# A change to a kernel

A Trainium2 kernel in raw Bass. Each change is traced through the code before it is run; then its result is given, and at the end why.

## The inputs

From the reference program:

~~~python
D_MODEL = 1024
BATCH = 1
SEQ = 256
DEPTH = 2
POOL_WINDOWS = (2, 4, 8, 16)
POOL_GROUP = 128
POOL_WIDTH = POOL_GROUP * len(POOL_WINDOWS)
ATTN_HEADS = 8
HEAD_DIM = 64
ATTN_WIDTH = ATTN_HEADS * HEAD_DIM
MOBA_BLOCK = 256
MOBA_TOPK = 3
Q_CHUNK = 64
RNN_BLOCKS = 10
RNN_BLOCK = 128
RNN_WIDTH = RNN_BLOCKS * RNN_BLOCK
RNN_CONV = 4
RG_C = 8.0
D_FF = 2816
FFN_CONV = 3
EPS = 1e-6
NEG_INF = -1e30
N_EVEN = (DEPTH + 1) // 2
N_ODD = DEPTH // 2
N_MIXERS = 2
N_SSD_LAYERS = (DEPTH + N_MIXERS - 1) // N_MIXERS
N_MLA_LAYERS = DEPTH // N_MIXERS
N_SUBLAYERS = 3
FFN_RES_WEIGHT = 0.5
NORM_EPS = 1e-6
SSD_EXPAND = 2
D_INNER = SSD_EXPAND * D_MODEL
SSD_HEAD_DIM = 64
SSD_HEADS = D_INNER // SSD_HEAD_DIM
SSD_GROUPS = 8
SSD_HEADS_PER_GROUP = SSD_HEADS // SSD_GROUPS
SSD_STATE = 128
SSD_CONV = 5
SSD_CHUNK = 128
SSD_CONV_CH = D_INNER + 2 * SSD_GROUPS * SSD_STATE
SSD_IN = D_INNER + SSD_CONV_CH + 2 * SSD_HEADS
SSD_NORM_GROUP = D_INNER // SSD_GROUPS
MLA_HEADS = 16
def setup_inputs(seed=0):
    out = dict(first_inputs(seed))
    for name, value in second_inputs(seed + 1).items():
        if name != "x":
            out[name + "_2"] = value
    return out
def setup_inputs(seed=0):
    import zlib
    import numpy as np
    out = dict(_drawn_inputs(seed))
    spreads = {}
    factors = {'pa_q_gain': 4.872,
     'pa_k_gain': 5.288,
     'rg_conv_b': 2.82,
     'rg_b_a': 8.0,
     'rg_b_x': 8.0,
     'ffn_conv_b': 4.939,
     'ssd_conv_b_2': 7.462,
     'ssd_d_2': 8.0,
     'ssd_norm_g_2': 3.054,
     'mla_q_norm_g_2': 8.0,
     'mla_kv_norm_g_2': 7.453,
     'mla_q_head_g_2': 8.0,
     'mla_k_head_g_2': 8.0}
    for name, (base, spread) in spreads.items():
        noise = np.random.default_rng([zlib.crc32(name.encode()), seed]).standard_normal(out[name].shape)
        drawn = base * np.exp(spread * noise) if base else spread * noise
        out[name] = jnp.asarray(drawn.astype(out[name].dtype))
    for name, factor in factors.items():
        out[name] = (out[name] * factor).astype(out[name].dtype)
    return out
~~~

## The kernel

This version passes the check below. Parts that the changes do not touch are left out, as marked.

~~~python
from contextlib import ExitStack
import numpy as np
import concourse.bass as bass
from concourse import mybir
F32 = mybir.dt.float32
F32R = mybir.dt.float32r
I32 = mybir.dt.int32
BF16 = mybir.dt.bfloat16
ALU = mybir.AluOpType
ACT = mybir.ActivationFunctionType
AX = mybir.AxisListType
P = 128
T = 256
# ... lines 14 to 65 left out
for _name, _s in [("nmix0", 8), ("nmix1", 8), ("nffn0", 8), ("nffn1", 8), ("pool_scale", 4),
# ... lines 67 to 71 left out
                  ("snorm", 16), ("mqn", 3), ("mkn", 2), ("mk_nope", 1), ("mk_rope", 1), ("mq_even", 2),
# ... lines 73 to 143 left out
def build(nc, x, slabs, par, con, tab, small, cvec, pos, wmod, out):
    with ExitStack() as ctx:
# ... lines 146 to 161 left out
        A1 = sb("A1", [P, 16, T])
        a2_at = (nc.sbuf_base + 31) // 32 * 32
        A2 = sb("A2", [P, 16, T])
        S = sb("S", [P, 4096])
        PAR = sb("PAR", [P, NPAR])
        CN = sb("CN", [P, NCON])
        modw = sb("modw", [P, MODW, D])
        cond = sb("cond", [P, D])
        posi = sb("posi", [P, T], I32)
        MOD = sb("MOD", [P, 2 * 72])
        MG = sb("MG", [P, 2 * 24])
        GT = sb("GT", [P, 2 * 24])
        R = sb("R", [P, 2 * T])
        c4 = sb("c4", [P, 4 * RNN])
        tiny = sb("tiny", [P, 256])
        zero = sb("zero", [1, P], BF16)
        CS = sb("CS", [P, T])
        CSQ = sb("CSQ", [P, 2, T])
        acr = sb("acr", [P, 3 * P], F32R)
        cols = sb("cols", [P, 4, 64])
        identr = sb("identr", [P, P], F32R)
        selr = sb("selr", [P, 64], F32R)
        pick = sb("pick", [P, 16], F32R)
        maskr = sb("maskr", [P, 2 * P], F32R)
        XG = over("XG", [P, KD, T], F32, hl_at)
        XGS = over("XGS", [P, KD, T + 2], F32, hl_at)
        TAIL = 12 * T * 4
        GG = over("GG", [P, RNN, T], F32, hh_at + TAIL)
        IX = over("IX", [P, RNN, T], F32, hl_at + TAIL)
        TH = over("TH", [P, RNN, T], F32, hl_at)
        XS = over("XS", [P, 16, T], F32, hh_at)
        XST = over("XST", [P, 16, 2, P], F32, hl_at)
        EX2 = [over(f"EX{k}", [P, 2, 6, P], F32, at + 16 * T * 4) for k, at in enumerate((hh_at, hl_at))]
        QH = over("QH", [P, MLA_H, T], F32, hh_at)
        KH = over("KH", [P, MLA_H, T], F32, hl_at)
        LAST_TANH, HALVES = S[:, 3584:4096], tiny[:, 240:252]
        MT = [S[:, at:at + 512] for at in (1024, 1536, 2560, 3072)]
        MT2 = [S[:, at:at + 1024].rearrange("p (h c) -> p h c", h=2) for at in (1024, 2560)]
        SW = A2[:, 0:12, :].rearrange("p a (b c) -> p (a b) c", c=P)
        INV = A2[:, 12:16, :]
        DIST = A1[:, 8:10, :].rearrange("p a t -> p (a t)")
        VT1 = A1[:, 10:14, :].rearrange("p (k a) t -> p k (a t)", k=2)
        VT2 = A2[:, 0:8, :].rearrange("p (k a) t -> p k (a t)", k=2)
        KR = A2[:, 9, :]
        LHL = HHL[:, :, 16:21, :]
        LH, LL = HH[:, 16:21, :], HL[:, 16:21, :]
        KPART, KVAR = A2[:, 10, :], A2[:, 11, :]
        KSPLIT = over("KSPLIT", [P, T], F32R, a2_at + 12 * T * 4)
        QSUM = A1[:, 6, :]
        PAD = 16
        UP = over("UP", [P, 3, 4, PAD + T], F32, hh_at)
        QKF = A1[:, 14, :]
        SLOPE = over("SLOPE", [P, HEADS1, P], F32R, hh_at + 14 * T * 4)
        DISTR = over("DISTR", [P, 2 * T], F32R, hh_at + 18 * T * 4)
        psum = ctx.enter_context(nc.psum_tensor("psum", [P, 8, 512], F32))
        bank = [psum[:, b, :] for b in range(8)]
        names = """par_loaded con_loaded ident_loaded slab_begun second_begun late_loaded hi_ready lo_ready slab_used even_evacuated odd_evacuated
            x_ready h_ready pair_summed lows_summed lows_added resid_ready squares_ready squares_folded sum_ready
            norm_ready xg_ready xg_early raw_kept shift_kept raw_made row_kept diag_ready spread_ready scaled_ready xh_ready lin_ready gelu_ready
            half_kept gate_made hidden_made hh_made first_queries vec_steps act_steps pool_steps identr_ready cond_ready cond_loaded
            mod_used mod_ready zero_ready angle_ready table_ready decay_z
            decay_u decay_l c4_ready qk_kept qk_sum qk_root qk_factor qk_spread qk_ready vt_ready
            pooled pool_mixed slopes_made dist_rounded cat_hi scores_ready shift_ready exp_ready prob_ready
            turn_ready turned_ready head_ready ri_ready it_ready ix_ready rg_exp
# ... lines 226 to 232 stand in the diff
        x_loaded = [sem(f"x_loaded{k}") for k in range(4)]
        raw_loaded = [sem(f"raw_loaded{k}") for k in range(RAW)]
        mod_loaded = [sem(f"mod_loaded{k}") for k in range(MODW)]
        evacuated = (q["even_evacuated"], q["odd_evacuated"])
        block = ctx.enter_context(nc.Block())
        def col(name, k=0, i=None, step=0):
            if name == "nmix0":
                return CN[:, CON["first_gain"] + k:CON["first_gain"] + k + 1]
            at = COL[name] + k
            return PAR[:, at:at + 1] if i is None else PAR[:, bass.ds(i * step + at, 1)]
        def col_span(name, w, k=0):
            return PAR[:, COL[name] + k:COL[name] + k + w]
        def con_mat(name, w=P):
            return CN[:, CON[name]:CON[name] + w]
        ident, ones = con_mat("ident"), con_mat("ones")
        def head_window(i):
            at = CON["head_rows"] + 2 - 2 * (i // 4)
            return CN[:, at:at + 32]
        def up_count(name, s):
            return evacuated[s % 2], (EV0, OD0)[s % 2][name] + s // 2 + 1
        def group_bank(g):
            at = T + 2 * max(g - 5, 0)
            return bank[2 if g < 5 else 3][:, at:at + 2]
        def spread_bank(g):
            b = (3, 2, 0, 1, 2, 0, 1, 2)[g]
            return bank[b][:, T:2 * T] if g < 2 else bank[b][:, 0:T]
        def ssd_count(s):
            return (q["conv_kept"], SSD_CONV[s] + 1) if s in SSD_CONV else (q["gate_kept"], SSD_GATE[s] + 1)
        @block.sync
        def _(sp):
            front = CON["pair64"]
            sp.dma_start(CN[:, 0:front], con[:, 0:front]).then_inc(q["ident_loaded"], 16)
            for k in range(4):
                sp.dma_start(X[:, 2 * k:2 * k + 2, :], x[:, 2 * k:2 * k + 2, :]).then_inc(x_loaded[k], 16)
            sp.dma_start(raw[:, 0, 0:HALF], slabs[0][:, 0:HALF]).then_inc(q["slab_begun"], 16)
            sp.dma_start(raw[:, 0, HALF:], slabs[0][:, HALF:]).then_inc(raw_loaded[0], 16)
            sp.dma_start(raw[:, 1, 0:HALF], slabs[1][:, 0:HALF]).then_inc(q["second_begun"], 16)
            sp.dma_start(raw[:, 1, HALF:], slabs[1][:, HALF:]).then_inc(raw_loaded[1], 16)
            sp.dma_start(PAR[:, :], par[:, :]).then_inc(q["par_loaded"], 16)
            sp.dma_start(CN[:, front:], con[:, front:]).then_inc(q["con_loaded"], 16)
            def load(k, n):
                if n - RAW in FIRST:
                    sp.wait_ge(q["slab_used"], n - RAW + 1)
                else:
                    sp.wait_ge(q["lo_ready"], 2 * (SPLITS[n - RAW] + 1))
                sp.dma_start(raw[:, k, :], slabs[n]).then_inc(raw_loaded[k], 16)
            for n in range(2, RAW):
                sp.dma_start(raw[:, n, :], slabs[n]).then_inc(raw_loaded[n], 16)
            done, loaded = units_after(), MODW
            for n in range(RAW, NSLABS):
                if n == N0["f0_up"]:
                    for k in range(MODW):
                        sp.dma_start(modw[:, k, :], wmod[k]).then_inc(mod_loaded[k], 16)
                while loaded < min(MODS, done[n - RAW] + MODW):
                    k = loaded % MODW
                    sp.wait_ge(q["mod_used"], loaded - MODW + 1)
                    sp.dma_start(modw[:, k, :], wmod[loaded]).then_inc(mod_loaded[k], 16)
                    loaded += 1
                load(n % RAW, n)
            assert loaded == MODS
            for m, w in ((0, 2), (2, 2), (4, 2), (6, 1), (7, 1)):
                sp.wait_ge(q["resid_ready"], RESID["g11_down"] + m + w)
                sp.dma_start(out[:, m:m + w, :], X[:, m:m + w, :]).then_inc(q["out_stored"], 16)
            sp.wait_ge(q["out_stored"], 80)
        @block.tensor
        def _(pe):
# ... lines 299 to 858 left out
            def latent_sums():
                pe.wait_ge(q["lat_kept"], 3)
# ... lines 861 to 868 left out
                pe.wait_ge(q["pe_scaled"], 1)
# ... lines 870 to 872 left out
                mm(bank[3][:, T:2 * T], CN[64:96, CON["ones"]:CON["ones"] + P], S[64:96, 9 * T:10 * T],
                   start=False, stop=True, skip_group_check=True).then_inc(q["lat_sum"], 1)
            def rope():
                pe.wait_ge(q["lat_root"], 1)
                pe.wait_ge(q["lat_row"], 1)
                mm(bank[3][:, 0:T], con_mat("rope_sum"), A1[:, 5, :], start=True,
                   stop=True).then_inc(q["rope_summed"], 1)
# ... lines 880 to 897 left out
            for s in range(4):
# ... lines 899 to 901 left out
                if s == 2:
                    pe.wait_ge(q["x_ready"], 84)
                    pe.wait_ge(q["lat_kept"], 2)
                    pe.wait_ge(q["lat_root"], 1)
# ... lines 906 to 1038 left out
        def _(act):
# ... lines 1040 to 1068 left out
            def norm(stage, gain=None, layer=0, shift=None, bank_of_sums=3, then=None):
# ... lines 1070 to 1078 left out
                def scaled(kt):
                    if shift is None:
                        f(XG[:, kt, :], X[:, kt, :], ACT.Copy,
                          scale=col(gain, kt)).then_inc(q["xg_ready"], 5 if k == 0 and kt == 7 else 1)
                    else:
                        f(XGS[:, kt, 0:T], X[:, kt, :], ACT.Copy,
                          scale=MG[:, at // 3 + kt:at // 3 + kt + 1]).then_inc(q["xg_ready"], 1)
                for m, w in ((0, 2), (2, 2), (4, 2), (6, 1), (7, 1)):
# ... lines 1087 to 1090 left out
                    f(S[:, m * T:(m + w) * T], X[:, m:m + w, :].rearrange("p a t -> p (a t)"),
                      ACT.Square).then_inc(q["squares_ready"], w)
# ... lines 1093 to 1097 left out
                def root():
                    act.wait_ge(q["sum_ready"], k + 1)
                    f(tiny[:, 52:54], bank[bank_of_sums][:, 0:2 * WIDE:WIDE], ACT.Sqrt, scale=1.0 / D,
# ... lines 1101 to 1136 left out
            def conv_ffn(stage, layer):
                def pair(p, i=None):
                    b = p % 2
                    for side in range(2):
# ... lines 1141 to 1150 left out
                        for m in range(2):
                            k = 2 * p + m + 22 * side
                            last = f(S[:, b * 1024 + side * 512 + m * T:b * 1024 + side * 512 + (m + 1) * T],
                                     source[:, m * T:(m + 1) * T], ACT.Identity,
                                     scale=col(f"fconv{layer}", 88 + k, i, 4),
                                     bias=col(f"fconvb{layer}", k, i, 4))
# ... lines 1157 to 1204 left out
            def attention(done, heads, scale, scores, first, also, begun=None, first_keys=T, values=None, last=None):
                depth = 3 if begun is None else 5
                def exps(h):
# ... lines 1208 to 1211 left out
                    for j in range(2):
                        at, seen = h % 4 * 512 + j * T, T if j else first_keys
                        last = f(S[:, at:at + seen], scores(h, j)[:, 0:seen], ACT.Exp, scale=scale(h, j),
# ... lines 1215 to 1244 left out
            for s in range(8):
# ... lines 1246 to 1254 left out
                if s < 4:
                    f(S[:, s * 512:(s + 1) * 512], b[:, :], ACT.Square).then_inc(q["qk_kept"], 1)
                    f(A1[:, 2 * s:2 * s + 2, :], b[:, :].rearrange("p (a t) -> p a t", a=2), ACT.Copy,
                      scale=col("q_gain" if s < 2 else "k_gain")).then_inc(evacuated[s % 2], 1)
# ... lines 1259 to 1267 left out
                if s == 4:
                    act.wait_ge(q["qk_sum"], 1)
                    f(QKF, bank[6][:, 0:T], ACT.Sqrt, scale=1.0 / HD1,
# ... lines 1271 to 1276 left out
            def pool_tiles(h):
                if h == 6:
                    act.wait_ge(q["pool_mixed"], 1)
                    for g in range(4):
                        f(XH[:, g, :], bank[6 + g // 2][:, g % 2 * T:(g % 2 + 1) * T], ACT.Copy,
                          scale=col("pool_scale", g)).then_inc(q["cat_hi"], 1)
# ... lines 1283 to 1289 left out
            def softplus_1():
                f(tiny[:, 20:30], col_span("lam", 10), ACT.Abs).then_inc(q["act_steps"], 1)
                act.wait_ge(q["act_steps"], 1)
                f(tiny[:, 20:30], tiny[:, 20:30], ACT.Exp, scale=-1.0).then_inc(q["decay_z"], 1)
                f(tiny[:, 50:51], col("a_log"), ACT.Exp).then_inc(q["decay_z"], 1)
# ... lines 1295 to 1299 left out
            def gate_tanhs(t):
                act.wait_ge(q["ri_ready"], t + 1)
                f(A1[:, t, :], bank[4 + t % 4][:, 0:T], ACT.Tanh, scale=0.5,
                  bias=c4[:, 2 * RNN + t:2 * RNN + t + 1])
                f(IX[:, t, :], bank[4 + t % 4][:, T:2 * T], ACT.Tanh, scale=0.5,
                  bias=c4[:, 3 * RNN + t:3 * RNN + t + 1]).then_inc(q["it_ready"], 1)
            def decays(u):
                for t in (2 * u, 2 * u + 1):
                    f(TH[:, t, :], A1[:, t, :], ACT.Tanh, scale=c4[:, t:t + 1],
                      bias=c4[:, t:t + 1]).then_inc(q["act_steps"], 1)
                for t in (2 * u, 2 * u + 1):
                    act.wait_ge(q["act_steps"], 1 + t + 1)
                    f(A1[:, t, :], A1[:, t, :], ACT.Exp, scale=c4[:, RNN + t:RNN + t + 1],
                      bias=c4[:, RNN + t:RNN + t + 1]).then_inc(q["rg_exp"], 1)
            act.wait_ge(q["c4_ready"], 1)
            for s in range(RNN):
# ... lines 1316 to 1325 left out
                if s < 5:
                    for m in range(2):
                        t = 2 * s + m
                        last = f(S[:, t * T:(t + 1) * T], source[:, m * T:(m + 1) * T], ACT.Identity,
                                 scale=col("rconv", 30 + t), bias=col("rconvb", t))
# ... lines 1331 to 1400 left out
            for s in range(25):
# ... lines 1402 to 1418 left out
                if s in SSD_CONV:
# ... lines 1420 to 1422 left out
                    for m in range(2):
                        k = 2 * SSD_TILES[c] + m
                        last = f(S[:, c % 2 * 512 + m * T:c % 2 * 512 + (m + 1) * T], b[:, m * T:(m + 1) * T],
                                 ACT.Identity, scale=col("sconv", 64 + k), bias=col("sconvb", k))
# ... lines 1427 to 1429 left out
                elif s == 24:
                    f(LAST_TANH, b[:, :], ACT.Tanh, scale=0.5)
                    f(A1[:, 14:16, :], b.rearrange("p (a t) -> p a t", a=2), ACT.Copy,
                      scale=0.5).then_inc(q["gate_kept"], 1)
# ... lines 1434 to 1440 left out
                if s == 17:
# ... lines 1442 to 1444 left out
                    f(S[0:64, 2304:2560], S[0:64, 2304:2560], ACT.Exp, scale=-1.0).then_inc(q["dt_z"], 1)
# ... lines 1446 to 1449 left out
                    f(S[0:64, 2816:3072], S[0:64, 3072:3328], ACT.Ln).then_inc(q["dt_ln"], 1)
                if s in (12, 13, 15, 16):
                    r = 2 * (12, 13, 15, 16).index(s)
                    keep_turned(r)
                    keep_turned(r + 1)
                if s == 18:
                    ssd_silu(15)
            def group_squares(g):
                act.wait_ge(q["yz_ready"], 2 * g + 2)
                f(S[:, g % 2 * 512:(g % 2 + 1) * 512].rearrange("p (a t) -> p a t", a=2),
                  A1[:, 2 * g:2 * g + 2, :], ACT.Square).then_inc(q["ysq_ready"], 1)
            def round_y(g):
                act.wait_ge(q["yn_ready"], g + 1)
                f(HH[:, 2 * g:2 * g + 2, :], A1[:, 2 * g:2 * g + 2, :], ACT.Copy).then_inc(q["yh_ready"], 1)
            def diagonals(k):
                act.wait_ge(q["yroot_ready"], k + 1)
                for g in (2 * k, 2 * k + 1):
                    for j in range(2):
                        last = f(A2[:, g, j * P:(j + 1) * P], ident, ACT.Copy,
                                 scale=tiny[:, 96 + 2 * g + j:97 + 2 * g + j])
                    last.then_inc(q["ydiag_ready"], 1)
            for h in range(4, SSD_H):
                exps(h)
                if h % 4 == 0 and h >= 8:
                    group_squares((h - 8) // 4)
                if h == 19:
                    diagonals(0)
                if h == 28:
                    round_y(0)
            split_hi(N0["ssd_out"] + 1)
            diagonals(1)
            group_squares(SSD_G - 2)
            round_y(1)
            group_squares(SSD_G - 1)
            diagonals(2)
            round_y(2)
            for g in range(2, SSD_G - 1):
                split_hi(N0["ssd_out"] + g)
                if g == 4:
                    diagonals(3)
                round_y(g + 1)
            split_hi(N0["ssd_out"] + 7)
            split_hi(N0["ssd_out"] + 8)
            act.wait_ge(q["mod_ready"], 3)
            norm("g01_up", None, 0, 48, then=ACT.Silu)
            gated_ffn("g01_up")
            down_stage("g01_down")
            act.wait_ge(q["mod_ready"], 4)
            norm("g10_up", None, 1, 0, then=ACT.Silu)
            gated_ffn("g10_up")
            down_stage("g10_down")
            act.wait_ge(q["mod_ready"], 5)
            norm("mla_in", None, 1, 24)
            for s in range(3):
                n = N0["mla_in"] + s
                if s != 1:
                    split_hi(n + 2)
                act.wait_ge(q["slab_used"], n + 1)
                b = bank[n % 4]
                if s == 0:
                    shifts_kept(0)
                    split_hi(n + 3)
                    b = S[:, 2560:3072]
                    shifted(b)
# ... lines 1514 to 1520 stand in the diff
                f(tiny[:, 116:118], bank[1][:, 0:2], ACT.Sqrt, scale=1.0 / 384, bias=tiny[:, 59:60])
                f(tiny[:, 118:120], bank[1][:, 2:4], ACT.Sqrt, scale=1.0 / 256, bias=tiny[:, 59:60])
                act.wait_ge(q["lat_row"], 1)
                f(R[:, 0:T], bank[3][:, 0:T], ACT.Sqrt, scale=1.0 / 256,
                  bias=tiny[:, 59:60]).then_inc(q["lat_root"], 1)
            def rope_rows(odd):
                if odd == 0:
                    act.wait_ge(q["rope_kept"], 1)
                rows = slice(0, 64) if odd else slice(64, P)
                f(KH[rows, odd:MLA_H:2, :],
                  KR[rows, :].rearrange("p (a t) -> p a t", a=1).to_broadcast([64, MLA_H // 2, T]),
                  ACT.Copy).then_inc(q["rope_laid"], 1)
            for u in range(8):
                n = N0["mla_uq"] + u // 2
                if u % 2 == 0:
                    split_hi(n + 2)
                    act.wait_ge(q["first_queries"], u // 2 + 1)
                else:
                    act.wait_ge(q["slab_used"], n + 1)
                if u >= 2:
                    act.wait_ge(q["mq_sum"], u - 1)
                f(S[:, u % 2 * 512:u % 2 * 512 + 512], bank[(4, 5, 6, 0, 1, 2, 4, 5)[u]][:, :],
                  ACT.Square).then_inc(q["mq_kept"], 1)
                if u == 1:
                    latent_roots()
                if u in (4, 5):
                    rope_rows(u - 4)
            def copy_keys(u):
                src = bank[(6, 0, 1, 2)[u]].rearrange("p (a t) -> p a t", a=2)
                for odd in range(2):
                    rows = slice(64 * odd, 64 * odd + 64)
                    last = f(KH[rows, 4 * u + odd:4 * u + odd + 3:2, :], src[rows], ACT.Copy,
                             scale=col("mk_nope")[rows])
                last.then_inc(q["mk_copied"], 1)
            for u in range(4):
                if u < 3:
                    act.wait_ge(q["mk_made"], u + 1)
                else:
                    act.wait_ge(q["slab_used"], N0["mla_ukv"] + 1)
                f(S[:, 2048 + u * 512:2560 + u * 512], bank[(6, 0, 1, 2)[u]][:, :],
                  ACT.Square).then_inc(q["mk_kept"], 1)
            copy_keys(3)
            act.wait_ge(q["mk_var"], 1)
            f(KVAR, KVAR, ACT.Sqrt).then_inc(q["mk_root"], 1)
            act.wait_ge(q["mq_var"], 1)
            f(tiny[:, 160:192], tiny[:, 128:160], ACT.Sqrt, bias=tiny[:, 59:60]).then_inc(q["mq_root"], 1)
            f(tiny[:, 61:62], tiny[:, 60:61], ACT.Exp)
            copy_keys(1)
            copy_keys(2)
            for r in range(4):
                if r < 3:
                    act.wait_ge(q["mv_made"], r + 1)
                else:
                    act.wait_ge(q["slab_used"], N0["mla_ukv"] + 2)
                f(VT2[:, r % 2, r // 2 * 512:(r // 2 + 1) * 512], bank[3 + r][:, :], ACT.Copy,
                  scale=tiny[:, 122 + r % 2:123 + r % 2]).then_inc(q["mv_kept"], 1)
            def next_slab(h):
                if h in (9, 11):
                    split_hi(N0["mla_out"] + (h - 9) // 2)
            score_banks = (0, 1, 6)
            attention(HEADS1, MLA_H, lambda h, j: tiny[:, 160 + 2 * h + j:161 + 2 * h + j],
                      lambda h, j: bank[score_banks[h % 3]][:, j * T:(j + 1) * T], 0, next_slab)
            for s in range(3):
                split_hi(N0["mla_out"] + s + 2)
            act.wait_ge(q["mod_ready"], 6)
# ... lines 1586 to 1589 left out
        def _(dve):
# ... lines 1591 to 1694 left out
            def norm(stage, gain=None, shift=None):
# ... lines 1696 to 1715 left out
                for kt in range(KD):
                    g = col(gain, kt) if shift is None else MG[:, gain + kt:gain + kt + 1]
# ... lines 1718 to 1727 left out
            def modulation(count):
                for n in range(units[0], min(units[0] + count, MODS)):
# ... lines 1730 to 1733 left out
                    v.tensor_tensor_reduce(out=w, in0=w, in1=cond[:, :], scale=1.0, scalar=0.0, op0=ALU.mult,
# ... lines 1735 to 1753 left out
            def conv_ffn(stage, layer, gelus):
                def pair(p, i=None):
                    b = p % 2
                    for side in range(2):
# ... lines 1758 to 1767 left out
                        for tap in (1, 2):
                            for m in range(2):
# ... lines 1770 to 1774 left out
                                last = stt(out=z, in0=source[:, m * T:(m + 1) * T - tap],
                                           scalar=col(f"fconv{layer}", (2 - tap) * 44 + k, i, 4), in1=z,
# ... lines 1777 to 1826 left out
            def attention(done, heads, banks, first, also, scale=None, first_keys=T):
                depth = 3
                def maxima(h):
# ... lines 1830 to 1833 left out
                    if scale is None:
                        stt(out=t[:, 2:4], in0=t[:, 0:2], scalar=-1.0, in1=tiny[:, 160 + 2 * h:162 + 2 * h],
                            op0=ALU.mult, op1=ALU.mult).then_inc(q["shift_ready"], 1)
                    else:
                        v.tensor_scalar(t[:, 2:4], t[:, 0:2], -scale, None, ALU.mult).then_inc(q["shift_ready"], 1)
# ... lines 1839 to 1842 left out
                def normalise(h):
                    t = tiny[:, h % 4 * 8:h % 4 * 8 + 8]
                    dve.wait_ge(q["exp_ready"], done + h + 1)
                    step.link(v.reciprocal(t[:, 6:8], t[:, 4:6]))
                    for j in range(2):
                        at, seen = h % 4 * 512 + j * T, T if j else first_keys
                        last = v.tensor_scalar(S[:, at:at + seen], S[:, at:at + seen], t[:, 6 + j:7 + j], None,
                                               ALU.mult)
                    last.then_inc(q["prob_ready"], 1)
                if also is None:
                    return maxima, normalise, low_pair
# ... lines 1854 to 1856 left out
                for h in range(heads):
                    if h + depth - 1 < heads:
                        maxima(h + depth - 1)
                    normalise(h)
                    also(h)
                    if h % 2 == 0 and 4 <= h < heads - 1:
                        low_pair(h // 2 - 2, h // 2 - 2)
                return low_pair
            cats = [0]
            def log1p_rest(z, u, lg, tmp, y, out_):
                step.link(v.tensor_scalar(tmp, u, 1.0, None, ALU.is_equal))
                step.link(stt(out=u, in0=u, scalar=-1.0, in1=tmp, op0=ALU.add, op1=ALU.add))
                step.link(v.reciprocal(u, u))
                step.link(v.tensor_tensor(lg, lg, u, ALU.mult))
                step.link(v.tensor_tensor(lg, lg, tmp, ALU.add))
                step.link(v.tensor_tensor(lg, lg, z, ALU.mult))
                return stt(out=out_, in0=y, scalar=0.0, in1=lg, op0=ALU.max, op1=ALU.add)
            v.memset(tiny[:, 60:61], 1.0)
            v.memset(tiny[:, 59:60], EPS)
            v.memset(zero[:, :], 0.0).then_inc(q["zero_ready"], 1)
            dve.wait_ge(q["ident_loaded"], 16)
            for kt in range(2, 6):
                dve.wait_ge(x_loaded[kt // 2], 16)
                v.tensor_scalar(XG[:, kt, :], X[:, kt, :], col("nmix0", kt), None, ALU.mult).then_inc(q["xg_early"], 1)
            norm("pa_in", "nmix0")
            dve.wait_ge(q["slab_used"], 1)
            unscaled(S[:, 2560:3072], two(bank[0])).then_inc(q["raw_kept"], 1)
            dve.wait_ge(q["par_loaded"], 16)
            def scale_pair(s):
                dve.wait_ge(q["qk_kept"], 4)
                dve.wait_ge(q["qk_spread"], s + 1)
                pair = A1[:, 2 * PAIRS[s]:2 * PAIRS[s] + 2, :]
                v.tensor_tensor(pair, pair, two(bank[PAIR_BANKS[s]][:, :]), ALU.mult).then_inc(q["qk_ready"], 1)
            for s in range(6):
                if s == 5:
                    scale_pair(0)
                    scale_pair(1)
                split_lo(s + 2)
                if s == 1:
                    dve.wait_ge(q["con_loaded"], 16)
                    v.tensor_copy(identr[:, :], ident)
                    v.tensor_copy(selr[:, :], con_mat("select", 64))
                    rows = ident.rearrange("p (g a c h) -> p a c g h", g=4, a=2, c=8)
                    v.tensor_tensor(pick[:, :].rearrange("p (c g h) -> p c g h", c=2, g=4), rows[:, 0, 0:2],
                                    rows[:, 1, 0:2], ALU.add)
                    v.tensor_copy(maskr[:, :], CN[:, CON["mask_f"]:CON["mask_f"] + 2 * P]).then_inc(q["identr_ready"], 1)
                    for h in range(HEADS1):
                        last = v.tensor_scalar(SLOPE[:, h, :], ident, 2.0 ** -(h + 1) * HD1 ** 0.5, None, ALU.mult)
                    last.then_inc(q["slopes_made"], 1)
                if s == 3:
                    dve.wait_ge(q["late_loaded"], 16 * 4)
                    v.tensor_copy(DISTR[:, :], DIST).then_inc(q["dist_rounded"], 1)
                if s == 4:
                    dve.wait_ge(q["qk_root"], 1)
                    v.reciprocal(QKF, QKF).then_inc(q["qk_factor"], 1)
            scale_pair(2)
            scale_pair(3)
            maxima, normalise, low_pair = attention(0, HEADS1, (6, 7, 0, 1), 4, None, HD1 ** -0.5, P)
            maxima(0)
            maxima(1)
            normalise(0)
            normalise(1)
            maxima(2)
            maxima(3)
            split_lo(8)
            normalise(2)
            normalise(3)
# ... lines 1924 to 1931 stand in the diff
            low_pair(1, 1)
            normalise(7)
            for g in range(4):
                dve.wait_ge(q["cat_hi"], g // 2 * 2 + 4)
                stt(out=XL[:, g, :], in0=bank[6 + g // 2][:, g % 2 * T:(g % 2 + 1) * T], scalar=col("pool_scale", g),
                    in1=XH[:, g, :].bitcast(F32), op0=ALU.mult, op1=ALU.subtract).then_inc(q["x_ready"], 1)
            low_pair(2, 6)
            split_lo(9)
            low_pair(3, 7)
            cats[0] = 1
            residual("pa_out")
            norm("f0_up", "nffn0")
            conv_ffn("f0_up", 0, 0)
            z, u, lg = tiny[:, 20:30], tiny[:, 30:40], tiny[:, 40:50]
            def softplus_1():
                dve.wait_ge(q["decay_z"], 2)
                v.tensor_scalar(u, z, 1.0, None, ALU.add).then_inc(q["decay_u"], 1)
            def softplus_2():
                dve.wait_ge(q["decay_l"], 1)
                step.link(v.tensor_scalar(c4[:, 30:40], col_span("lam", 10), -1.0, None, ALU.mult))
                step.link(log1p_rest(z, u, lg, c4[:, 0:10], c4[:, 30:40], c4[:, 20:30]))
                v.tensor_scalar(c4[:, 10:20], c4[:, 20:30], -4.0, None, ALU.mult)
                step.link(v.tensor_scalar(c4[:, 0:10], c4[:, 20:30], 4.0, None, ALU.mult))
                v.tensor_scalar(c4[:, 20:30], col_span("rba", 10), 0.5, None, ALU.mult)
                v.tensor_scalar(c4[:, 30:40], col_span("rbx", 10), 0.5, None, ALU.mult).then_inc(q["c4_ready"], 1)
            down_stage("f0_down", {3: softplus_1, 4: softplus_2}, mods=MODS_PER["f0_down"])
            residual("f0_down")
            norm("rg_in", "nmix1")
            def tiles(ap, u):
                return ap[:, 2 * u:2 * u + 2, :]
            def state_inputs(u):
                dve.wait_ge(q["it_ready"], 2 * u + 2)
                step.link(v.tensor_scalar(tiles(IX, u), tiles(IX, u), 0.5, 0.5, ALU.mult, ALU.add))
                v.tensor_tensor(tiles(IX, u), tiles(IX, u), two(S[:, u * 512:(u + 1) * 512]), ALU.mult)
                sq = S[:, 2560 + u % 2 * 512:3072 + u % 2 * 512]
                dve.wait_ge(q["rg_exp"], 2 * u + 2)
                step.link(v.tensor_tensor(two(sq), tiles(A1, u), tiles(A1, u), ALU.mult))
                stt(out=tiles(TH, u), in0=two(sq), scalar=1.0, in1=tiles(TH, u), op0=ALU.add,
                    op1=ALU.mult).then_inc(q["rg_arg"], 1)
            for s in range(8):
                n = N0["rg_in"] + s
                if s == 7:
                    state_inputs(4)
                split_lo(n + 2)
                source = bank[n % 4]
                if s == 0:
                    source = S[:, 3584:4096]
                    dve.wait_ge(q["slab_used"], n + 1)
                    unscaled(source, two(bank[n % 4])).then_inc(q["raw_kept"], 1)
                    dve.wait_ge(q["raw_kept"], norms[0])
                if s < 5:
                    dve.wait_ge(q["lin_ready"], LIN["rg_in"] + s + 1)
                    marks = [0, 0]
                    for tap in (1, 2, 3):
                        for m in range(2):
                            t = 2 * s + m
                            zt = S[:, t * T + tap:(t + 1) * T]
                            if tap > 1:
                                step.wait(marks[m])
                            last = stt(out=zt, in0=source[:, m * T:(m + 1) * T - tap],
                                       scalar=col("rconv", (3 - tap) * 10 + t), in1=zt, op0=ALU.mult, op1=ALU.add)
                            if tap < 3:
                                marks[m] = step.put(last)
                    last.then_inc(evacuated[s % 2], 1)
                if 3 <= s <= 6:
# ... lines 1997 to 2031 left out
            def angles_1():
                step.link(v.tensor_copy(CS[:, :], posi[:, :]))
                step.link(v.tensor_scalar(CS[:, :], CS[:, :], col("inv_freq"), None, ALU.mult))
# ... lines 2035 to 2042 left out
            def rope_table():
                dve.wait_ge(q["table_ready"], 1)
                step.link(v.tensor_scalar(CS[:, :], CS[:, :], con_mat("sign", 1), None, ALU.mult))
                for b, name in ((0, "mq_even"), (1, "mq_odd")):
                    last = v.tensor_scalar(CSQ[:, b, :], CS[:, :], col(name), col(name, 1), ALU.mult, ALU.add)
                step.link(last)
                step.link(v.tensor_scalar(CS[:, :], CS[:, :], col("mk_rope"), None, ALU.mult))
# ... lines 2050 to 2052 left out
            for s in range(25):
# ... lines 2054 to 2062 left out
                if s in SSD_CONV:
# ... lines 2064 to 2066 left out
                    for k, d in ((0, 2), (1, 1), (3, -1), (4, -2)):
                        for m in range(2):
# ... lines 2069 to 2076 left out
                            last = stt(out=zt, in0=src, scalar=col("sconv", 32 * k + 2 * SSD_TILES[c] + m), in1=zt,
# ... lines 2078 to 2108 left out
            def gate_y(pair):
# ... lines 2110 to 2119 left out
                step.link(stt(out=t, in0=XS[:, pair, :], scalar=col("skip", pair),
                              in1=bank[2 + pair % 2][:, 0:T], op0=ALU.mult, op1=ALU.add))
                v.tensor_tensor(A1[:, pair, :], A1[:, pair, :], t, ALU.mult).then_inc(q["yz_ready"], 1)
            def scale_group(g):
                dve.wait_ge(q["yspread_ready"], g + 1)
                for k in (2 * g, 2 * g + 1):
                    last = stt(out=A1[:, k, :], in0=A1[:, k, :], scalar=col("snorm", k), in1=spread_bank(g),
                               op0=ALU.mult, op1=ALU.mult)
                last.then_inc(q["yn_ready"], 1)
            def group_rest(g):
                dve.wait_ge(q["yh_ready"], g + 1)
                v.tensor_tensor(HL[:, 2 * g:2 * g + 2, :], A1[:, 2 * g:2 * g + 2, :],
                                HH[:, 2 * g:2 * g + 2, :].bitcast(F32), ALU.subtract).then_inc(q["h_ready"], 1)
            dve.wait_ge(q["cols_ready"], 1)
            for pair in range(16):
                E, g, h = EX2[pair % 2], pair // 2, 2 * pair + 1
                dve.wait_ge(q["decay_made"], h + 1)
                step.link(v.tensor_tensor(E[:, :, 0:4:3, :], E[:, :, 0:4:3, :], E[:, :, 4:6, :], ALU.add))
                if pair % 2 == 0:
                    dve.wait_ge(q["cb_ready"], g + 1)
                if pair >= 2:
                    dve.wait_ge(q["y_ready"], pair - 1)
                v.tensor_tensor(MT2[pair % 2], E[:, :, 0:4, :].rearrange("p h b t -> p h (b t)"),
                                bank[g % 2].rearrange("p (a c) -> p a c", a=1).to_broadcast([P, 2, 512]),
                                ALU.mult).then_inc(q["mt_ready"], 2)
                if 1 <= pair < 15:
                    gate_y(pair - 1)
                if pair == 0:
                    split_lo(N0["ssd_out"])
                if pair == 3:
                    dve.wait_ge(*ssd_count(24))
                    step.link(stt(out=A1[:, 14:16, :], in0=two(LAST_TANH), scalar=1.0, in1=A1[:, 14:16, :],
                                  op0=ALU.add, op1=ALU.mult))
                if pair == 14:
                    group_rest(0)
            gate_y(14)
            scale_group(1)
            group_rest(1)
            gate_y(15)
            split_lo(N0["ssd_out"] + 1)
            scale_group(2)
            for g in range(2, SSD_G - 1):
                split_lo(N0["ssd_out"] + g)
                group_rest(g)
                scale_group(g + 1)
                if g == 3:
                    dve.wait_ge(q["ysum_ready"], 8)
                    v.tensor_copy(tiny[:, 76:80], bank[3][:, T + 2:T + 6]).then_inc(q["ysum_kept"], 1)
                if g >= 5:
                    modulation(MODS_PER["ssd_out"])
            split_lo(N0["ssd_out"] + 7)
            group_rest(7)
            residual("ssd_out", 8)
            norm("g01_up", 16, 48)
            gated_ffn("g01_up", mods=MODS_PER["g01_up"])
            down_stage("g01_down", mods=MODS_PER["g01_down"])
            residual("g01_down", 16)
            norm("g10_up", 24, 72)
            gated_ffn("g10_up", mods=MODS_PER["g10_up"])
            down_stage("g10_down", mods=MODS_PER["g10_down"])
            residual("g10_down", 24)
            norm("mla_in", 32, 96)
            for s in range(3):
                n = N0["mla_in"] + s
                if s != 1:
                    split_lo(n + 2)
                source = bank[n % 4]
                if s == 0:
                    source = S[:, 2560:3072]
                    dve.wait_ge(q["shift_kept"], 2)
                    unscaled(source, psum[:, 0:2, 0:T]).then_inc(q["raw_kept"], 1)
# ... lines 2191 to 2199 stand in the diff
                    else:
                        v.tensor_tensor(A1[:, 5, :], src, CS[:, :], ALU.mult).then_inc(q["pe_scaled"], 1)
            def latent_rows():
                dve.wait_ge(q["lat_sum"], 1)
                step.link(v.tensor_scalar(KPART, bank[3][:, T:2 * T], 1.0 / (96 * 256), EPS / 256,
                                          ALU.mult, ALU.add))
                stt(out=KPART, in0=bank[3][:, 0:T], scalar=256 * EPS, in1=KPART, op0=ALU.add,
                    op1=ALU.mult).then_inc(q["lat_row"], 1)
            def latent_factors():
                dve.wait_ge(q["lat_root"], 1)
                step.link(v.reciprocal(tiny[:, 120:124], tiny[:, 116:120]))
                step.link(stt(out=tiny[:, 124:128], in0=tiny[:, 120:124], scalar=1.0 / 96, in1=tiny[:, 120:124],
                              op0=ALU.mult, op1=ALU.mult))
                dve.wait_ge(q["rope_summed"], 1)
                v.tensor_tensor(KR, bank[3][:, 0:T], R[:, 0:T], ALU.mult).then_inc(q["rope_kept"], 1)
            for u in range(8):
                n = N0["mla_uq"] + u // 2
                if u % 2 == 0:
                    split_lo(n + 2)
                dve.wait_ge(q["mq_kept"], u + 1)
                v.tensor_tensor(QH[:, 2 * u:2 * u + 2, :], two(bank[(4, 5, 6, 0, 1, 2, 4, 5)[u]][:, :]), CSQ[:, :, :],
                                ALU.mult).then_inc(q["mq_ready"], 1)
                if u == 0:
                    v.memset(bank[7][:, 0:T], 0.0).then_inc(q["mq_cleared"], 1)
                if u == 1:
                    latent_rows()
                if u == 3:
                    latent_factors()
            def per_head(at, n):
                return tiny[:, at:at + 2].rearrange("p (a t) -> p a t", a=1).to_broadcast([P, n, 2])
            def heads_of(ap, n):
                return ap.rearrange("p (a t) -> p a t", a=n)
            raw_q, fac_q = tiny[:, 128:160], tiny[:, 160:192]
            dve.wait_ge(q["mk_kept"], 1)
            for odd in range(2):
                rows = slice(64 * odd, 64 * odd + 64)
                last = v.tensor_scalar(KH[rows, odd:odd + 3:2, :], two(bank[6][rows, :]), col("mk_nope")[rows], None,
                                       ALU.mult)
            step.link(last)
            dve.wait_ge(q["mq_sum"], 8)
            v.tensor_copy(QSUM, bank[7][:, 0:T]).then_inc(q["mq_rows"], 1)
            dve.wait_ge(q["mk_sum"], 1)
            stt(out=KVAR, in0=bank[5][:, 0:T], scalar=1.0 / 96, in1=KPART, op0=ALU.mult,
                op1=ALU.add).then_inc(q["mk_var"], 1)
            dve.wait_ge(q["mq_cols"], 1)
            v.tensor_tensor(heads_of(raw_q, 16), bank[7][:, T:T + 32].rearrange("p (t a) -> p a t", t=2),
                            per_head(124, 16), ALU.mult).then_inc(q["mq_var"], 1)
            dve.wait_ge(q["mk_root"], 1)
            step.link(v.reciprocal(KVAR, KVAR))
            high_and_low(KSPLIT, KVAR).then_inc(q["mk_factor"], 1)
            dve.wait_ge(q["mq_root"], 1)
            step.link(v.reciprocal(raw_q, fac_q))
            step.link(stt(out=heads_of(fac_q, 16), in0=heads_of(raw_q, 16), scalar=96 ** -0.5,
                          in1=per_head(120, 16), op0=ALU.mult, op1=ALU.mult))
            def scale_keys(k):
                at = 4 * (k // 2) + k % 2
                if k == 0:
                    dve.wait_ge(q["rope_laid"], 2)
                if k >= 2:
                    dve.wait_ge(q["mk_copied"], (2, 3, 1)[k // 2 - 1])
                dve.wait_ge(q["mk_spread"], k + 1)
                v.tensor_tensor(KH[:, at:at + 3:2, :], KH[:, at:at + 3:2, :], two(bank[7 if k else 2][:, :]),
                                ALU.mult).then_inc(q["mk_ready"], 1)
            for k in range(3):
# ... lines 2264 to 2359 left out
def _layout(i):
# ... lines 2361 to 2404 left out
    par = {"nmix0": i["norm_mix"][0], "nmix1": i["norm_mix"][1], "nffn0": i["norm_ffn"][0],
# ... lines 2406 to 2413 left out
           "snorm": i["ssd_norm_g_2"][0], "mqn": i["mla_q_norm_g_2"][0], "mkn": i["mla_kv_norm_g_2"][0],
# ... lines 2415 to 2443 left out
~~~

## The check

Each version is built for the chip and then run in the instruction-level simulator with its race detector on. The run must end, and the outputs must be finite and agree with the reference within bounds. A version can fail by a data race, a semaphore race, a deadlock, NaN or inf, wrong values, a read of memory that it has not written, or a refusal by the build. The simulator fills memory that was never written with NaN and refuses most reads of bytes that still belong to an earlier tile. The race detector takes semaphore waits and drains, with what follows from them, as order. Queue order serves between TensorE's matmuls and transposes, except in the row-tile case below; on another engine it does not order a compute instruction's write after an earlier compute instruction's read, whatever the distance. It also counts as data races, when nothing orders them, two engines on one PSUM bank and 32-partition quadrant, reads included; two matmuls from different row tiles of one tiling mode into one bank and quadrant; and two Pool instructions in which different Q7 cores both read or both write the same 16 partitions, the cores being counted from each operand's start partition. A wait on an engine's compute instruction covers its earlier compute instructions. Most reads of SBUF or PSUM bytes last written under another tensor's name are refused, padding included.

## Change 1, to the kernel above

~~~diff
--- before.py
+++ after.py
@@ -226,7 +226,7 @@
             rg_arg rg_root rg_evacuated rg_gate rg_state rg_high silu_ready conv_kept gate_kept dt_z dt_u dt_log dt_kept dt_ln exponents_ready xs_turn xs_turned
             col_turn cols_ready cb_ready expo_ready decay_made mt_ready y_ready yz_ready
             ysq_ready ysq_folded ysum_ready ysum_kept yroot_ready ydiag_ready yspread_ready yn_ready
-            yh_ready lat_kept lat_sum lat_root lat_hi lat_row pe_scaled rope_summed
+            yh_ready lat_high lat_kept lat_sum lat_root lat_hi lat_row pe_scaled rope_summed
             rope_kept mq_cleared mq_kept mq_sum mq_rows mq_cols mq_var mq_root mq_ready mk_made mk_kept mk_copied rope_laid mk_sum mk_var mk_root
             mk_factor mk_spread mk_ready mv_made mv_kept out_stored""".split()
         q = {name: sem(name) for name in names}
@@ -1514,7 +1514,7 @@
                 for t in (2 * s, 2 * s + 1):
                     if t < 5:
                         f(LH[:, t, :], b[:, t % 2 * T:(t % 2 + 1) * T], ACT.Copy,
-                          scale=col("mqn", t) if t < 3 else col("mkn", t - 3))
+                          scale=col("mqn", t) if t < 3 else col("mkn", t - 3)).then_inc(q["lat_high"], 1)
                 f(S[:, (2 * s + 4) * T:(2 * s + 6) * T], b[:, :], ACT.Square).then_inc(q["lat_kept"], 1)
             def latent_roots():
                 act.wait_ge(q["lat_sum"], 1)
@@ -1924,8 +1924,8 @@
             maxima(4)
             maxima(5)
             maxima(6)
+            normalise(4)
             maxima(7)
-            normalise(4)
             normalise(5)
             low_pair(0, 0)
             normalise(6)
@@ -2191,9 +2191,8 @@
                     split_lo(n + 3)
                 for t in (2 * s, 2 * s + 1):
                     src = source[:, t % 2 * T:(t % 2 + 1) * T]
-                    if t % 2 == 0:
-                        dve.wait_ge(q["lat_kept"], s + 1)
                     if t < 5:
+                        dve.wait_ge(q["lat_high"], t + 1)
                         stt(out=LL[:, t, :], in0=src, scalar=col("mqn", t) if t < 3 else col("mkn", t - 3),
                             in1=LH[:, t, :].bitcast(F32), op0=ALU.mult,
                             op1=ALU.subtract).then_inc(q["x_ready"], 1 if t < 4 else 4)
~~~

### Trace

1. The diff by hunk.
 - Names: one semaphore, `lat_high`, is added.
 - Scalar engine, `mla_in`: each `LH[:, t, :]` copy for t < 5 increments `lat_high` by 1.
 - Vector engine, first attention: `normalise(4)` moves ahead of `maxima(7)`. It touches S, `tiny`, and the semaphores `exp_ready`, `vec_steps` and `prob_ready`.
 - Vector engine, `mla_in`: the wait on `lat_kept` >= s + 1 at even t goes. A wait on `lat_high` >= t + 1 comes in for t < 5. It touches `LL`, `A1[:, 5, :]` and the source bank.

2. Semaphore name and counts. `q = {name: sem(name) for name in names}` creates the new one. Increments: s=0 gives t=0,1, s=1 gives t=2,3, s=2 gives t=4, total 5. Waits are 1, 2, 3, 4, 5. Only the scalar engine increments it, so each value means exactly one copy. The printed stage occurs once, and each wait can be met. The printed names stay short of the 256 on the core, of which some are reserved, though the full total cannot be formed from the printed lines.

3. The moved `normalise(4)`. It waits for `exp_ready` >= 5 and so needs the exponentials of head 4, which need shift 5. Could this close a cycle? `maxima(4)`, `maxima(5)` and `maxima(6)` are all issued before it, so seven shifts are out. `exps(4)` reads S from 0 (4 % 4 * 512), and head 4's shift does not depend on `maxima(7)`. `normalise(4)` writes `tiny[:, 4:8]` parts and `maxima(7)` uses `tiny[:, 24:32]`: slots 0 and 3, disjoint. Order among normalise calls stays 4, 5, 6, 7, so `prob_ready` keeps its meaning. The tensor engine's and exps' inner waits are left out; the printed lines show no cycle.

4. `mla_in`, s=0. Scalar: `b = S[:, 2560:3072]`, then `shifted(b)`, then copies at t=0 and 1, then Square writes S columns 1024 to 1536. Vector: `source = S[:, 2560:3072]`. At t=0 it waits for `lat_high` >= 1, which covers the scalar engine's earlier instructions, including the shift. It then reads `LH[:, 0, :]`, written under the same name, and the source in SBUF. The scalar copy of t=1 and the Square also only read that source. Two readers in SBUF do no harm, and Square's destination is disjoint. This trip closes.

5. `mla_in`, s=1. Scalar: `b = bank[n % 4]` is not replaced, since the S substitution stands under `if s == 0`. Its instructions are the copy of t=2 (columns 0 to 256), with `lat_high` to 3, the copy of t=3 (columns 256 to 512), with `lat_high` to 4, and `f(S[:, 1536:2048], b[:, :], ACT.Square)`, with `lat_kept` to 2. Vector: `source = bank[n % 4]` with the same n, so the same bank. Does anything hold the vector read back until Square is done? The old line `dve.wait_ge(q["lat_kept"], s + 1)` did, with value 2. Now t=2 needs only `lat_high` >= 3, which the first copy gives.

6. After that value the vector engine's `stt(out=LL[:, 2, :], in0=src, ...)` reads the bank's columns 0 to 256. The scalar copy of t=3 reads the bank's other half and Square reads the whole bank, all on 128 partitions. Nothing orders either against the vector read. At t=3 the wait of 4 orders both copies but still not Square. The Trainium skill's PSUM page states that two different engines on one bank and quadrant at the same time collide, reads by ScalarE and VectorE included, even at disjoint columns. The check counts that pair as a data race.

7. `mla_in`, s=2. The wait of 5 at t=4 leaves Square of the bank unordered with the `LL[:, 4, :]` read. At t=5 the vector engine takes the else branch, with no wait of its own, and reads the bank for `A1[:, 5, :]`, again beside Square. The same conflict repeats.

8. Operands elsewhere: shapes and dtypes of every instruction are unchanged, and no space is added. `LL` reads `LH[:, t, :]` only after its copy's increment, so values are right apart from the bank conflict.

9. Weighing. The reordering in attention and the counts close. The removed `lat_kept` wait was what separated the scalar engine's reads from the vector engine's reads of one PSUM bank, and `lat_high` comes before the last of them. The pair is unordered on every schedule, from s=1 on. The forecast is a data race on a PSUM bank.

Verdict before the run: it fails with a data race (chance of passing: 4 in 100).

### Result

The version failed with a data race.

~~~text
PsumBankConflict: PSUM bank conflict (core 0): DVE READ(psum) and the earlier Activation READ(psum) both use PSUM bank 2, partitions 0-31, and nothing orders them: the earlier instruction is Activation instruction #1270 and engine DVE is only synchronized with Activation instructions through #1268.
Prior Instruction I-12825 : ACT Activation out=[dt.float32@S_set+1536:[[4096, 128], [1, 512]]] in=[dt.float32@psum_set+1024:[[4096, 128], [1, 512]], 0, 1, 0] func=ActivationFunctionType.Square  update:S[lat_kept]++1
Current Instruction I-16697 : DVE TensorScalarPtr wait:S[lat_high]>=3 out=[dt.float32r@HHL_set+10240:[[11264, 128], [1, 256]]] in=[dt.float32@psum_set+1024:[[4096, 128], [1, 256]], dt.float32@PAR_set+890:[[900, 128], [1, 1]], dt.float32@HHL_set+4608:[[11264, 128], [1, 256]]] op0=AluOpType.mult reverse0=False op1=AluOpType.subtract reverse1=False apply_transpose=False is_tensor_scalar_addr=False is_scalar_tensor_tensor=True is_tensor_tensor_scan=False negate_second_output=False  update:S[x_ready]++1
~~~

## Trying a fix

Steps 5 and 6 found it: DVE's t=2 read of bank 2 waits for `lat_high` >= 3, covering ACT #1268, while the `lat_kept` Square is #1270. A repair needs `lat_kept` >= s + 1 before bank reads; s=2, including the `A1[:, 5, :]` read, needs it too, but s=0 reads S.

~~~diff
--- before.py
+++ after.py
@@ -2192,4 +2192,6 @@
                 for t in (2 * s, 2 * s + 1):
                     src = source[:, t % 2 * T:(t % 2 + 1) * T]
+                    if s > 0 and t % 2 == 0:
+                        dve.wait_ge(q["lat_kept"], s + 1)
                     if t < 5:
                         dve.wait_ge(q["lat_high"], t + 1)
~~~

At t=2 and t=4 the vector engine now waits for the Square, so both copies and the Square precede every bank read, t=3 and t=5 included. At s=0 the early start on `lat_high` stays, and both engines only read S. The counts are 2 and 3 of three increments, met before the scalar engine needs anything from these reads. What remains is an order that the s=0 wait gave to a left-out line; the `lat_kept` wait at t=2 restores it soon after. Chance of passing: 94 in 100.

The patched version passed the check.

The run confirms that the bank conflict is gone with the rest of the change in place; the patched version was not run on a chip. The patch cures the fault and gives up the early start at s = 1 and s = 2, keeping it at s = 0. Two forecast phrases are loose: "both copies" fits s = 1, while s = 2 has one, and "both engines only read S" omits Square's write to the disjoint `S[:, 1024:1536]`.

## Why change 1 failed

The rule that decides the case is that two engines on one PSUM bank and quadrant need an order between them, reads included. It comes from the check and the skill's PSUM page. Before the change, the removed `lat_kept` wait held each bank read until Square, the scalar engine's last read of that bank in the same trip, was done. The page measured ScalarE read against VectorE read as a hardware error with mostly wrong data, so on a chip the reads can return wrong data when the two overlap.

The trace in hindsight. The forecast was right, and by the right cause. Steps 5 and 6 decided it. The message names the bank, which the trace left open.

Step 3 has one false detail: "`exps(4)` reads S from 0". `exps` writes there, since `f(S[:, at:at + seen], scores(h, j)[:, 0:seen], ...)` has S as its output; the start at 0 is correct. Step 3 also rests on left-out lines for the body of `maxima` and the exponentials' waits. The patched version leaves that move in place and passed, so its doubt about a cycle is settled. Step 7's second conflict, at s = 2, follows from the code but no message names it, and no run tested the wait there alone.

To carry over. When a wait on a stage's last instruction is replaced by one on an earlier instruction, list the producer's remaining accesses to the same PSUM bank and quadrant, reads included; each needs an order with the consumer's access. A source in SBUF at one trip may be a bank at the next.
